# A change to a kernel

A Trainium2 kernel in raw Bass. Each change is traced through the code before it is run; then its result is given, and at the end why.

## The inputs

From the reference program:

~~~python
D_MODEL = 1024
BATCH = 1
SEQ = 1024
DEPTH = 1
CHUNK = 64
N_MIXERS = 3
N_HEADS = 16
HEAD_DIM = D_MODEL // N_HEADS
Q_BLOCK = 128
SG_CHUNK = 128
SG_WIDTH = D_MODEL
SG_GROUPS = 8
SG_GROUP_DIM = SG_WIDTH // SG_GROUPS
CONV_WIDTH = 31
D_FF = 4 * D_MODEL
N_A = (DEPTH + 2) // N_MIXERS
N_B = (DEPTH + 1) // N_MIXERS
N_C = DEPTH // N_MIXERS
EPS = 1e-6
D_MIX = D_MODEL
D_POOL = D_MIX // 4
POOL_WINDOWS = (2, 4, 8, 16)
N_POOL_GROUPS = len(POOL_WINDOWS)
POOL_GROUP = D_POOL // N_POOL_GROUPS
D_RWKV = D_MIX - D_POOL
HEAD_SIZE = 64
N_RWKV_HEADS = D_RWKV // HEAD_SIZE
D_DECAY_LORA = 64
D_AAA_LORA = 64
D_GATE_LORA = 128
D_RWKV_IN = 3 * D_RWKV + D_DECAY_LORA + D_AAA_LORA + D_GATE_LORA
D_IN = D_POOL + D_RWKV_IN
N_GROUPS = 4
EXPERTS_PER_GROUP = 8
N_EXPERTS = N_GROUPS * EXPERTS_PER_GROUP
TOP_K = 2
D_EXPERT = D_MODEL // 4
ROW_BLOCK = 128
LN_EPS = 1e-5
LNX_EPS = 64e-5
DEEPNORM_ALPHA = (2.0 * DEPTH) ** 0.25
DEEPNORM_BETA = (8.0 * DEPTH) ** -0.25
def setup_inputs(seed=0):
    out = dict(first_inputs(seed))
    for name, value in second_inputs(seed + 1).items():
        if name != "x":
            out[name + "_2"] = value
    return out
def setup_inputs(seed=0):
    import zlib
    import numpy as np
    out = dict(_drawn_inputs(seed))
    spreads = {}
    factors = {'norm_mix': 4.219,
     'fox_q_norm': 5.695,
     'fox_k_norm': 6.257,
     'a0_2': 4.622,
     'k_k_2': 23.644,
     'k_a_2': 3.193,
     'lnx_b_2': 28.92,
     'ln1_b_2': 3.768,
     'router_group_b_2': 4.998,
     'router_expert_b_2': 7.635,
     'ln2_b_2': 5.52,
     'w_up_2': 4.148,
     'lnx_g_2': 3.401}
    for name, (base, spread) in spreads.items():
        noise = np.random.default_rng([zlib.crc32(name.encode()), seed]).standard_normal(out[name].shape)
        drawn = base * np.exp(spread * noise) if base else spread * noise
        out[name] = __import__('jax').numpy.asarray(drawn.astype(out[name].dtype))
    for name, factor in factors.items():
        out[name] = (out[name] * factor).astype(out[name].dtype)
    return out
~~~

## The kernel

This version passes the check below. Parts that the changes do not touch are left out, as marked.

~~~python
from contextlib import ExitStack
import concourse.bass as bass
from concourse import mybir
F32 = mybir.dt.float32
BF16 = mybir.dt.bfloat16
I32 = mybir.dt.int32
U32 = mybir.dt.uint32
ALU = mybir.AluOpType
ACT = mybir.ActivationFunctionType
AX = mybir.AxisListType
P = 128
S = 1024
D = 1024
TT = S // P
# ... lines 15 to 18 left out
QKV = 3 * D
# ... lines 20 to 23 left out
    def __init__(self, nc, tag):
        self.nc, self.tag, self.stack = nc, tag, ExitStack()
# ... lines 26 to 30 left out
    def sb(self, name, shape, dt=F32):
        return self.stack.enter_context(self.nc.sbuf_tensor(f"{self.tag}_{name}", shape, dt))
    def ps(self, name, shape, dt=F32):
        return self.stack.enter_context(self.nc.psum_tensor(f"{self.tag}_{name}", shape, dt))
    def sem(self, name):
        handle = self.stack.enter_context(self.nc.semaphore(f"{self.tag}_{name}"))
        USED.append(handle)
        return handle
# ... lines 39 to 53 left out
    ident = scope.sb("ident", [P, P])
    ones = scope.sb("ones", [P, P])
    cumul = scope.sb("cumul", [P, P])
# ... lines 57 to 80 left out
        last = nc.tensor.matmul(pmod[:, m:m + 1], lhsT=acc[m // KT][:, (m % KT) * P:(m % KT + 1) * P],
                                rhs=ones[:, 0:1], start=True, stop=True)
# ... lines 83 to 100 left out
        acc = main[:, 0:2, 2 * D:3 * D]
        cols_in = s.sem("cols_in")
        x_in = [s.sem("x_in0"), s.sem("x_in1")]
# ... lines 104 to 209 left out
def stage_qkv(nc, hT, wf, fb, wf_in, w_qkv, qk_gain, main, sums, ss, f_rows, gates, norm, gain):
    CHUNKS = QKV // QN
# ... lines 212 to 223 left out
        ps = s.ps("ps", [P, 8, NB])
# ... lines 225 to 231 left out
        gain_in, mm, taken, part, squared, summed = (s.sem(n) for n in "gain_in mm taken part squared summed".split())
# ... lines 233 to 237 left out
        steps = [(c, i, name) for c in range(CHUNKS) for i in range(4) for name in order(i)]
# ... lines 239 to 362 left out
                def gather(c, i):
                    dve.wait_ge(taken, 4 * c + i + 1)
                    add(c, i, "c11", block_of(c, i, "c11"), "m2", first_copy)
                    add(c, i, "u2", u2, "m6", first_copy)
                    dve.wait_ge(part, part_at(c, i, "u2"))
                    if c < NORMED:
                        reduce_squares(c, i, "c11")
                    add(c, i, "u3", u3, "m7", u2)
                    add(c, i, "u4", u2, "m5", u2)
                    dve.wait_ge(part, part_at(c, i, "u3"))
                    add(c, i, "c22", block_of(c, i, "c22"), "m5", u3)
                    add(c, i, "c21", block_of(c, i, "c21"), "m4", u3)
                    if c < NORMED:
                        reduce_squares(c, i, "c22")
                        reduce_squares(c, i, "c21")
                    dve.wait_ge(part, part_at(c, i, "u4"))
                    add(c, i, "c12", block_of(c, i, "c12"), "m3", u2)
                    if c < NORMED:
                        reduce_squares(c, i, "c12")
                    dve.wait_ge(part, part_at(c, i, "c12"))
# ... lines 383 to 448 left out
    def __init__(self):
        self.at = {}
# ... lines 451 to 459 left out
        p, pos = g // TT, g % TT
# ... lines 461 to 476 left out
def stage_attention(nc, x, xres, qkv, norm, gain, tail, f_rows, w_ada, w_o, silu, ada_acc, ident, ident16, future16):
    first = attention_turns()
    with Scope(nc, "att") as s:
# ... lines 480 to 505 left out
        with nc.Block() as block:
# ... lines 507 to 530 left out
            def _(pe):
# ... lines 532 to 540 left out
                def scores(g):
# ... lines 542 to 544 left out
                    for c in range(parts_of(g)):
# ... lines 546 to 550 left out
                        for h in range(2):
                            hp = slice(h * HD, (h + 1) * HD)
                            ins = nc.tensor.matmul(score[:, 2 * (m % 2) + h, 0:n * P].rearrange("p (a b) -> p a b", b=P),
# ... lines 554 to 572 left out
                def with_v(g):
                    p, pos, i = g // TT, g % TT, tile_of(g)
# ... lines 575 to 596 left out
                for g in range(STEPS):
                    p, pos = g // TT, g % TT
# ... lines 599 to 614 left out
            def _(dve):
# ... lines 616 to 641 left out
                def out_rows(p, half):
# ... lines 643 to 661 left out
                for g in range(STEPS):
                    p, pos = g // TT, g % TT
# ... lines 664 to 682 left out
            def _(act):
# ... lines 684 to 702 left out
                def exps(g, h):
                    p, pos, i = g // TT, g % TT, tile_of(g)
# ... lines 705 to 713 left out
                for g in range(STEPS):
                    p, pos = g // TT, g % TT
# ... lines 716 to 752 left out
def finish_pass(nc, dve, C, gate, xres, t1, ended, base, copied):
    m1, m5, m6, m7, m2, m4, m3 = (C[:, i, :] for i in range(7))
    done = [0]
# ... lines 756 to 759 left out
    def row(c, t, n, from_step):
        cs = slice(n * NB, (n + 1) * NB)
        dve.wait_ge(ended, from_step)
        scaled = step(nc.vector.tensor_tensor(c, c, gate[:, cs], ALU.mult))
# ... lines 764 to 793 left out
def stage_out_mlp(nc, main, tail, early, w1, w2, w_head, xres, ada_acc, b_ada, cols, modc, gates, ones, ident):
# ... lines 795 to 799 left out
    with Scope(nc, "mlp") as s:
# ... lines 801 to 805 left out
        ps = s.ps("ps", [P, 8, NB])
# ... lines 807 to 823 left out
        mm, gated, added = s.sem("mm"), s.sem("gated"), s.sem("added")
        sq_done, var_ok, root, rstd_ok, xn_done, turned, h_taken = (
            s.sem(n) for n in "sq_done var_ok root rstd_ok xn_done turned h_taken".split())
        x_turned, x_taken, head_in = s.sem("x_turned"), s.sem("x_taken"), s.sem("head_in")
        w1_in = [s.sem(f"w1_in{n}") for n in range(2)]
        w2_in = [s.sem(f"w2_in{n}") for n in range(4)]
        up, down, taken, part, squared = s.sem("up"), s.sem("down"), s.sem("taken"), s.sem("part"), s.sem("squared")
# ... lines 831 to 854 left out
        def slot(j):
# ... lines 856 to 870 left out
        with nc.Block() as block:
# ... lines 872 to 912 left out
            def _(pe):
# ... lines 914 to 989 left out
                def down_product(g, j, name):
# ... lines 991 to 995 left out
                    T, S = down_sum[j % 2][0:3], down_sum[j % 2][3]
# ... lines 997 to 1118 left out
            def _(dve):
                def sums_of(n):
                    A11, A12, A21, A22 = (w1s[:, n % 2, k0:k0 + HK, f * P:(f + 1) * P]
                                          for f, k0 in ((0, 0), (0, HK), (1, 0), (1, HK)))
                    S = [sums[n % 2][:, i, :].rearrange("p (k f) -> p k f", k=HK) for i in range(4)]
# ... lines 1124 to 1156 left out
                def gather(n, j):
                    dve.wait_ge(taken, n + 1)
                    add(n, "u2", u2, "m6", first_copy)
                    dve.wait_ge(part, part_at(n, "u2"))
                    add(n, "u3", u3, "m7", u2)
                    add(n, "u4", u4, "m5", u2)
                    dve.wait_ge(part, part_at(n, "u3"))
                    add(n, "c22", c22, "m5", u3)
                    square(n, 2 * j + 1, QB, c22, "c22")
                    add(n, "c11", corner, "m2", first_copy)
                    square(n, 2 * j, 0, corner, "c11")
                    dve.wait_ge(squared, square_at(n, "c11"))
                    add(n, "c21", corner, "m4", u3)
                    square(n, 2 * j + 1, 0, corner, "c21")
                    dve.wait_ge(squared, square_at(n, "c21"))
                    add(n, "c12", corner, "m3", u4)
                    square(n, 2 * j, QB, corner, "c12")
                    dve.wait_ge(squared, square_at(n, "c12"))
                def down_sums(g, j, i, x):
                    at = FPAIRS * g + j
                    T, S = down_sum[j % 2][0:3], down_sum[j % 2][3]
# ... lines 1178 to 1291 left out
class Steps:
    def __init__(self, sem, names):
        self.sem, self.names = sem, names.split()
    def at(self, i, name):
        return i * len(self.names) + self.names.index(name) + 1
class Early:
    def __init__(self, scope, par_all):
        self.par_all = par_all
        self.ws = scope.sb("ws", [P, 3, KT, P])
        self.up = scope.sb("up", [P, 3, P])
        self.gains = scope.sb("gains", [P, PAIRS * P])
        self.cst = scope.sb("cst", [P, 4 + LEVELS + 1, WIN])
        self.head_of = scope.sb("head_of", [P, 2])
        self.keep = scope.sb("keep", [P, 2 * P])
def stage_pool(nc, main, tail, early, head_cols, pool_w, inv_count, lora_in, gate, xres, y_dram, ident, pre, A):
    PAD = 16
    LORA, POOLED = (3, 2), (1, 0)
    GROUP_ORDER = LORA + POOLED
    with Scope(nc, "pool") as s:
# ... lines 1311 to 1314 left out
        ps = s.ps("ps", [P, 8, NB])
        ws = early.rearrange("p (n k c) -> p n k c", n=4, k=KT)
# ... lines 1317 to 1319 left out
        acc = main[:, 6:8, 0:PAD + S]
# ... lines 1321 to 1323 left out
        mm, copied, cleared, ended = s.sem("mm"), s.sem("copied"), s.sem("cleared"), s.sem("ended")
        x_turned, x_taken, v, mapped, pooled, scaled, lora, bent = (
            s.sem(n) for n in "x_turned x_taken vector_step mapped pooled scaled lora bent".split())
        def place(half, n):
# ... lines 1328 to 1414 left out
                def done(ins):
                    step[0] += 1
                    ins.then_inc(v, 1)
                    dve.wait_ge(v, step[0])
# ... lines 1419 to 1460 left out
def stage_rwkv(nc, ps, main, tail, early, pre, w_rkv, lora_up, ln_rows, lora_in, w_mix, ident):
    UT = 2 * P
    UNITS = PAIRS * WPAIRS
    NW = UT // WIN
# ... lines 1465 to 1467 left out
    with Scope(nc, "rwkv") as s:
        ws, up, par_all, gains, cst, head_of, keep = pre.ws, pre.up, pre.par_all, pre.gains, pre.cst, pre.head_of, pre.keep
        xT, mixT = main[:, :, 2 * D:3 * D], main[:, :, 0:D]
# ... lines 1471 to 1533 left out
        def rows(e):
# ... lines 1535 to 1544 left out
        def each_unit(eng, body, around_last=None):
# ... lines 1546 to 1553 left out
        with nc.Block() as block:
# ... lines 1555 to 1917 left out
            def _(dve):
                tt, ts, stt = nc.vector.tensor_tensor, nc.vector.tensor_scalar, nc.vector.scalar_tensor_tensor
# ... lines 1920 to 1926 left out
                def body(q, col, new_pair, prev, win, nxt):
# ... lines 1928 to 1943 left out
                    def get(steps, unit, name, exists):
                        if exists:
                            wait(dve, steps, unit, name)
# ... lines 1947 to 2066 left out
def layer_norm_steps(nc, dve, src, stats, mv, g_row, b_row, n, done, root_ready, rooted):
# ... lines 2068 to 2072 left out
    done(nc.vector.reciprocal(mv[:, 2:3], mv[:, 2:3]))
# ... lines 2074 to 2076 left out
GROUPS = 4
PER_GROUP = 8
EXPERTS = GROUPS * PER_GROUP
D_EXP = D // 4
LOGITS = GROUPS + EXPERTS
MAX_MORE = S // P - 1
OVERFLOW = 2 * S // P - 1
BLOCKS = EXPERTS + OVERFLOW
# ... lines 2085 to 2106 stand in the diff
        ei = s.sb("ei", [P, 2, TT])
# ... lines 2108 to 2133 stand in the diff
                sp.dma_start(wr[:], w_router).then_inc(c_in, 16)
                sp.dma_start(br[:], b_router.partition_broadcast(P)).then_inc(c_in, 16)
                sp.dma_start(cnt[:], counts_in.partition_broadcast(P)).then_inc(c_in, 16)
                for n in range(AHEAD):
                    sp.dma_start(gu[n], w_gu[n]).then_inc(g_in, 16)
                    sp.dma_start(dn[n], w_d[n]).then_inc(g_in, 16)
                for t in range(TT):
                    sp.wait_ge(h_ready, t + 1)
                    sp.dma_start(h_dram[t * P:(t + 1) * P, :], hres[:, t, :]).then_inc(h_out, 16)
                sp.wait_ge(h_out, 16 * TT)
                sp.wait_ge(g_in, 32 * AHEAD)
            @block.tensor
            def _(pe):
# ... lines 2147 to 2151 left out
                def turn(t):
                    pe.wait_ge(h_ready, t + 1)
                    if t:
                        pe.wait_ge(taken, 2 * t)
# ... lines 2156 to 2159 left out
                def logits(t):
                    pe.wait_ge(taken, 2 * t + 2)
# ... lines 2162 to 2167 left out
                def count(t):
# ... lines 2169 to 2172 left out
                    last = nc.tensor.matmul(out, lhsT=cumul[:], rhs=both[:, t, :], start=True, stop=(t == 0))
                    if t:
                        last = nc.tensor.matmul(out, lhsT=ones[:], rhs=sums[:, t, :], start=False, stop=True)
                    if t == TT - 1:
# ... lines 2177 to 2182 stand in the diff
                        pe.wait_ge(mm_taken, t - 1)
                    mix(t, 0, range(KT))
                    mix(t, 1, range(0, 4))
                    turn(t - 1)
                    mix(t, 1, range(4, KT)).then_inc(mm, 1)
# ... lines 2188 to 2204 stand in the diff
                    act.wait_ge(turned, t + 1)
                    if t >= 2:
                        act.wait_ge(logit, t - 1)
                    for c in range(2):
                        nc.scalar.copy(hT[:, t % 2, 4 * c:4 * c + 4, :],
                                       ps[:, 4 + c, :].rearrange("p (k t) -> p k t", k=4)).then_inc(taken, 1)
# ... lines 2211 to 2216 left out
                act.wait_ge(exp_in, 2)
                nc.scalar.activation(gx[:], gx[:], ACT.Exp).then_inc(exps, 1)
                nc.scalar.activation(soft[:, 0, :], soft[:, 0, :], ACT.Exp).then_inc(exps, 1)
                act.wait_ge(exps, 2)
# ... lines 2221 to 2226 stand in the diff
                tt, ts, stt, red, ttr = (nc.vector.tensor_tensor, nc.vector.tensor_scalar, nc.vector.scalar_tensor_tensor,
                                         nc.vector.tensor_reduce, nc.vector.tensor_tensor_reduce)
                def done(ins):
                    step[0] += 1
                    ins.then_inc(v, 1)
                    dve.wait_ge(v, step[0])
                def normalise(t):
                    b = 2 * (t % 2)
                    h = hres[:, t, :]
                    dve.wait_ge(mm, t + 1)
# ... lines 2237 to 2240 left out
                    dve.sem_inc(h_ready, 1)
# ... lines 2242 to 2246 left out
                iota_g, iota_e, iota_p = cnt[:, IG:IG + GROUPS], cnt[:, IE:IE + EXPERTS], cnt[:, IOTA:IOTA + P]
                limits = cnt[:, IJ:IJ + MAX_MORE]
                def route(t):
# ... lines 2250 to 2252 left out
                    gl, el = lg[:, t, 0:GROUPS], lg[:, t, GROUPS:]
                    first_max(gl, iota_g, g4[:, 0, :], top[:, t, 0:1], top[:, t, 3:4], g4[:, 1, :])
                    done(ts(gx[:, t, :], gl, top[:, t, 0:1], None, ALU.subtract))
                    by_group = em[:].rearrange("p (g e) -> p g e", g=GROUPS)
                    done(tt(by_group, el.rearrange("p (g e) -> p g e", g=GROUPS),
                            g4[:, 1, :].unsqueeze(2).to_broadcast([P, GROUPS, PER_GROUP]), ALU.mult))
                    done(ts(g4[:, 2, :], g4[:, 1, :], -1.0, FAR, ALU.add, ALU.mult))
                    done(tt(by_group, by_group, g4[:, 2, :].unsqueeze(2).to_broadcast([P, GROUPS, PER_GROUP]), ALU.add))
                    first_max(em[:], iota_e, e32[:], top[:, t, 1:2], ei[:, 0, t:t + 1], oh[:, 0, t, :])
                    done(stt(out=em[:], in0=oh[:, 0, t, :], scalar=-3.0 * FAR, in1=em[:], op0=ALU.mult, op1=ALU.add))
# ... lines 2263 to 2281 stand in the diff
                done(nc.vector.memset(row[:, 2, :], 1.0))
                for t in range(TT):
                    normalise(t)
# ... lines 2285 to 2287 left out
                        route(t - 1)
                    if t >= 2:
                        find_slot(t - 2)
# ... lines 2291 to 2297 stand in the diff
                done(red(row[:, 1, :], more[:], AX.X, ALU.add))
# ... lines 2299 to 2307 stand in the diff
                done(tt(blk[:, 0], blk[:, 0], turns[:], ALU.add))
                done(tt(blk[:, 0], blk[:, 0], ei[:], ALU.subtract))
# ... lines 2310 to 2336 stand in the diff
        idx = s.sb("idx", [P, NW], I32)
        xT = s.sb("xT", [P, 2, KT, P])
        sil = s.sb("sil", [P, 2, D_EXP])
        hid = s.sb("hid", [P, 2, D_EXP])
        hT = s.sb("hT", [P, 2, 2, P])
        y = s.sb("y", [P, 2, D])
# ... lines 2343 to 2348 stand in the diff
        class Ring:
            pass
        pipe, more = Ring(), Ring()
        for ring, tag in ((pipe, "p"), (more, "o")):
# ... lines 2353 to 2359 stand in the diff
        r_in, g_in = s.sem("r_in"), [s.sem(f"g_in{n}") for n in range(RING)]
        weighed, scaled, summed, added, centre, squared, rooted, inverse, shifted, ready, stored = (s.sem(n) for n in (
# ... lines 2362 to 2367 stand in the diff
            def _(sp):
                def load(b, n):
                    sp.dma_start(gu[n], w_gu[b]).then_inc(w_in[n], 16)
                    sp.dma_start(dn[n], w_d[b]).then_inc(w_in[n], 16)
# ... lines 2372 to 2375 left out
                for n in range(2):
                    sp.dma_start(rows[:, n, :], ln_rows[n].partition_broadcast(P)).then_inc(r_in, 16)
                for n in range(2):
                    sp.sem_inc(w_in[n], 32)
                    sp.wait_ge(x_in[n], 16)
# ... lines 2381 to 2391 left out
                with sp.Fori(0, OVERFLOW) as b:
                    with sp.If(b < n_over):
                        e = sp.value_load(over[0:1, bass.ds(b, 1)], min_val=0, max_val=EXPERTS - 1)
                        sp.wait_ge(more.downed, b + 1)
                        sp.dma_start(gu[0], w_gu[e]).then_inc(o_w_in, 16)
                        sp.dma_start(dn[0], w_d[e]).then_inc(o_w_in, 16)
# ... lines 2398 to 2401 left out
                        sp.sem_inc(o_stored, 1)
                for t in range(TT):
                    sp.wait_ge(ready, t + 1)
                    sp.dma_start(out_rows[t * P:(t + 1) * P, :], hres[:, t, :]).then_inc(stored, 16)
                sp.wait_ge(stored, 16 * TT)
            @block.gpsimd
# ... lines 2408 to 2420 stand in the diff
                        pool.sem_inc(gate, 1)
                        gather(NW * j + n, n, bass.ds(NW * j + n, 1))
                pool.wait_ge(pipe.x_turned, EXPERTS)
                n_over = number_of_overflow(pool)
# ... lines 2425 to 2430 stand in the diff
                        pool.sem_inc(gate, 1)
                        nc.gpsimd.indirect_dma_start(out=xg[:, 0, :], out_offset=None, in_=h_dram,
                                                     in_offset=bass.IndirectOffsetOnAxis(ap=idx[:, 0:1], axis=0)
                                                     ).then_inc(o_x_in, 16)
                        pool.wait_ge(o_y_out, 16 * b + 16)
                        pool.sem_inc(gate, 1)
                for n in range(2):
                    pool.wait_ge(y_out[n], 16 * (EXPERTS // 2 + 1))
                pool.sem_inc(gate, 1)
                for t in range(TT):
                    if t >= RING:
                        pool.wait_ge(summed, t - RING + 1)
                    for c in range(2):
                        nc.gpsimd.indirect_dma_start(out=yg[:, t % RING, c, :], out_offset=None, in_=y_dram,
                                                     in_offset=bass.IndirectOffsetOnAxis(ap=dest[:, c, t:t + 1], axis=0)
                                                     ).then_inc(g_in[t % RING], 16)
            @block.tensor
            def _(pe):
# ... lines 2449 to 2468 left out
                def p_turn_x(b, n, turn):
                    pe.wait_ge(x_in[n], 16 * turn)
                    pe.wait_ge(pipe.x_taken, b + 1)
                    turn_x(pipe, b, n)
                def p_up(b, n, turn):
                    pe.wait_ge(w_in[n], 32 * turn)
                    pe.wait_ge(pipe.x_taken, b + 2)
# ... lines 2476 to 2495 left out
                pe.sem_inc(pipe.gated, 2)
                pe.sem_inc(pipe.h_turned, 2)
                pe.sem_inc(pipe.downed, 2)
                pe.sem_inc(more.downed, 1)
                pe.sem_inc(more.x_turned, 1)
# ... lines 2501 to 2510 left out
                for b in range(EXPERTS - NW, EXPERTS):
                    if b + 1 < EXPERTS:
                        p_up(b + 1, (b + 1) % NW, EXPERTS // NW)
                    p_turn_h(b, b % NW)
# ... lines 2515 to 2526 stand in the diff
                        up(more, b, 0)
                        pe.wait_ge(more.hidden, b + 1)
                        turn_h(more, b, 0)
# ... lines 2530 to 2535 stand in the diff
            def _(act):
                def take_x(ring, b, n):
                    nc.scalar.copy(xT[:, n % 2, :, :].rearrange("p a b -> p (a b)"),
                                   px[:].rearrange("p a b -> p (a b)")).then_inc(ring.x_taken, 1)
# ... lines 2540 to 2555 left out
                act.sem_inc(pipe.x_taken, 1)
                act.sem_inc(pipe.y_taken_a, 1)
# ... lines 2558 to 2592 left out
            def _(dve):
# ... lines 2594 to 2613 left out
                def finish(t):
                    dve.wait_ge(rooted, t + 1)
                    nc.vector.reciprocal(mv[:, t, 3:4], mv[:, t, 3:4]).then_inc(inverse, 1)
                    dve.wait_ge(inverse, t + 1)
# ... lines 2618 to 2623 stand in the diff
                nc.vector.memset(eps[:], LN_EPS).then_inc(scaled, 1)
                for t in range(TT):
                    nc.vector.tensor_scalar(hres[:, t, :], hres[:, t, :], ALPHA, None, ALU.mult).then_inc(scaled, 1)
                dve.sem_inc(pipe.hidden, 2)
                dve.sem_inc(pipe.h_taken, 2)
                dve.sem_inc(pipe.y_taken_v, 1)
                dve.sem_inc(y_out[0], 16)
                dve.sem_inc(y_out[1], 16)
                dve.sem_inc(o_stored, 1)
# ... lines 2633 to 2638 left out
                        p_take_y(b, n, 2 * j + n // 2 + 1)
                for b in range(EXPERTS - NW, EXPERTS):
                    if b + 1 < EXPERTS:
# ... lines 2642 to 2647 stand in the diff
                    with dve.If(b < n_over):
                        dve.wait_ge(more.silu, b + 1)
                        hidden(more, b, 0)
# ... lines 2651 to 2657 left out
                for t in range(TT):
                    dve.wait_ge(summed, t + 1)
                    nc.vector.tensor_tensor_reduce(out=hres[:, t, :], in0=ps[:, 2 * (t % RING):2 * (t % RING) + 2, :].rearrange("p a b -> p (a b)"),
# ... lines 2661 to 2665 left out
                    if t >= 2:
                        dve.wait_ge(ready, t - 1)
# ... lines 2668 to 2672 left out
                dve.wait_ge(ready, TT)
def first_program(nc, A, scope, xres, f_rows, consts):
    ident, ones, cumul, ident16, future16 = consts
    main = scope.sb("main", [P, TT, QKV])
    gates = scope.sb("gates", [P, 2, D])
# ... lines 2678 to 2691 left out
    early = scope.sb("early", [P, 8 * NB])
    stage_out_mlp(nc, main, tail, early[:], A["w1"], A["w2"], A["w_head"], xres, ada_acc, A["b_ada"], cols, modc, gates, ones, ident)
    return main, tail, early[:], gates, norm[:]
def second_program(nc, A, scope, main, tail, early, gates, norm, xres, h_dram, y_dram, out_rows, consts):
    ident, ones, cumul = consts[:3]
    with Scope(nc, "mixing") as x:
        with Scope(nc, "pre") as p:
            pre = Early(p, norm.rearrange("p t h -> p (t h)")[:, 0:PAIRS * WPAIRS * NPAR])
            stage_pool(nc, main, tail, early, A["head_cols"], A["pool_w"], A["inv_count"], gates, gates[:, 1, :], xres, y_dram, ident, pre, A)
            ps = x.ps("ps", [P, 8, NB])
            stage_rwkv(nc, ps, main, tail, early, pre, A["w_rkv"], A["lora_up"], A["ln1"], gates, A["w_mix"], ident)
        dest = scope.sb("dest", [P, 2, TT], I32)
# ... lines 2704 to 2717 stand in the diff
    k, m = w.shape
    return w.reshape(k // P, P, m // n, n).transpose(2, 1, 0, 3)
def layouts_second(np, I):
# ... lines 2721 to 2724 left out
    head = np.concatenate([pool, rw[:, 3 * dr:]], axis=1)
# ... lines 2726 to 2757 left out
def layouts_third(np, I):
    gu = np.concatenate([I["exp_gate_2"][0], I["exp_up_2"][0]], axis=2)
    counts = np.concatenate([np.arange(GROUPS), np.arange(EXPERTS), np.arange(OVERFLOW), P * np.arange(1, MAX_MORE + 1),
# ... lines 2761 to 2785 left out
def kernel(**inputs):
# ... lines 2787 to 2789 left out
    I = {k: np.asarray(v) for k, v in inputs.items()}
    L = {**layouts_first(np, I), **layouts_second(np, I), **layouts_third(np, I)}
    nc = _bacc.Bacc("TRN2", target_bir_lowering=False, num_devices=1)
    arrays, A = {}, {}
    for name, a in L.items():
        a = np.ascontiguousarray(a)
        arrays[f"in_{name}"] = a
        A[name] = nc.dram_tensor(f"in_{name}", a.shape, mybir.dt.from_np(a.dtype), kind="ExternalInput").ap()
    out = nc.dram_tensor("out_0", (1, S, D), F32, kind="ExternalOutput").ap()
    h_rows = nc.dram_tensor("h_rows", (S, D), F32, kind="Internal").ap()
    f_rows = nc.dram_tensor("f_rows", (HEADS, S), F32, kind="Internal").ap()
    y_rows = nc.dram_tensor("y_rows", (ROWS, D), F32, kind="Internal").ap()
    USED.clear()
    with Scope(nc, "all") as g:
        consts = constants(nc, g)
        xres = g.sb("xres", [P, TT, D])
        main, tail, early, gates, norm = first_program(nc, A, g, xres, f_rows, consts)
# ... lines 2807 to 2810 left out
~~~

## The check

Each version is built for the chip and then run in the instruction-level simulator with its race detector on. The run must end, and the outputs must be finite and agree with the reference within bounds. A version can fail by a data race, a semaphore race, a deadlock, NaN or inf, wrong values, a read of memory that it has not written, or a refusal by the build. The simulator fills memory that was never written with NaN and refuses most reads of bytes that still belong to an earlier tile.

## Change 1, to the kernel above

~~~diff
--- before.py
+++ after.py
@@ -2085,22 +2085,34 @@
 ROWS = BLOCKS * P
 FAR = 1e30
 IOTA = GROUPS + EXPERTS + OVERFLOW + MAX_MORE
-def stage_mix_route(nc, ps, mixT, ws, rows, hres, h_dram, w_router, b_router, counts_in, dest, wgt, over, tok_of_row, w_gu, w_d, gu, dn,
+class Routing:
+    def __init__(self, scope):
+        self.cnt = scope.sb("cnt", [P, IOTA + P])
+        self.top = scope.sb("top", [P, TT, 4])
+        self.gx = scope.sb("gx", [P, TT, GROUPS])
+        self.soft = scope.sb("soft", [P, 4, TT])
+        self.tok = scope.sb("tok", [P, TT])
+        self.row = scope.sb("row", [P, 6, EXPERTS])
+        self.place = scope.sb("place", [P, 2, TT])
+        self.blk = scope.sb("blk", [P, 4, 2, TT])
+        self.in_more = scope.sb("in_more", [P, 2, TT, OVERFLOW])
+        self.ob = scope.sb("ob", [P, OVERFLOW + 1])
+        self.x_in = [scope.sem(f"x_in{n}") for n in range(4)]
+def stage_mix_route(nc, ps, mixT, ws, rows, hres, h_dram, w_router, b_router, counts_in, dest, tok_of_row, routing, xg, w_gu, w_d, gu, dn,
                     ones, cumul, ident):
     IG, IE, IB, IJ = 0, GROUPS, GROUPS + EXPERTS, GROUPS + EXPERTS + OVERFLOW
     AHEAD = 2
+    cnt, top, gx, soft, tok = routing.cnt, routing.top, routing.gx, routing.soft, routing.tok
+    row, place, blk, x_in = routing.row, routing.place, routing.blk, routing.x_in
     with Scope(nc, "mixr") as s:
         stats = s.sb("stats", [P, 2, 6])
         mv = s.sb("mv", [P, 3])
         hT = s.sb("hT", [P, 2, KT, P])
         wr = s.sb("wr", [P, KT, LOGITS])
         br = s.sb("br", [P, LOGITS])
-        cnt = s.sb("cnt", [P, IOTA + P])
         lg = s.sb("lg", [P, TT, LOGITS])
-        top = s.sb("top", [P, TT, 4])
         own = s.sb("own", [P, TT])
         g4 = s.sb("g4", [P, 3, GROUPS])
-        gx = s.sb("gx", [P, TT, GROUPS])
         em = s.sb("em", [P, EXPERTS])
         e32 = s.sb("e32", [P, EXPERTS])
         oh = s.sb("oh", [P, 2, TT, EXPERTS])
@@ -2108,26 +2120,23 @@
         both = s.sb("both", [P, TT, EXPERTS])
         sums = s.sb("sums", [P, TT + 1, EXPERTS])
         pos = s.sb("pos", [P, 2, TT])
-        past = s.sb("past", [P, 2, MAX_MORE])
+        past = s.sb("past", [P, 2, TT, MAX_MORE])
         turns = s.sb("turns", [P, 2, TT])
-        place = s.sb("place", [P, 2, TT])
-        slot = s.sb("slot", [P, 2, TT, P])
+        slot = s.sb("slot", [P, 2, 2, P])
+        toh = s.sb("toh", [P, 2, TT, EXPERTS])
         base = s.sb("base", [P, 2 * TT, EXPERTS])
-        blk = s.sb("blk", [P, 4, 2, TT])
-        in_blk = s.sb("in_blk", [P, 2 * TT, BLOCKS])
-        row = s.sb("row", [P, 6, EXPERTS])
         more = s.sb("more", [P, EXPERTS, MAX_MORE])
-        ble = s.sb("ble", [P, OVERFLOW, EXPERTS])
-        ob = s.sb("ob", [P, OVERFLOW + 1])
-        soft = s.sb("soft", [P, 4, TT])
         toki = s.sb("toki", [P, TT], I32)
-        tok = s.sb("tok", [P, TT])
         c_in, g_in = s.sem("c_in"), s.sem("g_in")
         mm, mm_taken, v, root_ready, rooted, h_ready, h_out = (s.sem(n) for n in
                                                                "mm mm_taken vector_step root_ready rooted h_ready h_out".split())
         turned, taken, logit, lg_taken, both_ready, counted, pos_taken, total = (
             s.sem(n) for n in "turned taken logit lg_taken both_ready counted pos_taken total".split())
-        exp_in, exps, blocked, found, ready, tok_ready = (s.sem(n) for n in "exp_in exps blocked found ready tok_ready".split())
+        exp_in, exps, slotted, found, ready, tok_ready = (s.sem(n) for n in "exp_in exps slotted found ready tok_ready".split())
+        rows_known, slotted_half = s.sem("rows_known"), s.sem("slotted_half")
+        acc = s.sb("acc", [P, EXPERTS])
+        def rows_at(t):
+            return ps[:, 4, 0:EXPERTS] if t >= TT - 2 else ps[:, 7, (TT + 1) * EXPERTS:(TT + 2) * EXPERTS]
         with nc.Block() as block:
             @block.sync
             def _(sp):
@@ -2177,6 +2186,14 @@
                         last = nc.tensor.matmul(ps[:, 7, TT * EXPERTS:(TT + 1) * EXPERTS], lhsT=ones[:], rhs=sums[:, TT, :],
                                                 start=True, stop=True)
                     last.then_inc(counted, 1)
+                def first_rows(t):
+                    pe.wait_ge(slotted, t + 1)
+                    if t >= TT - 2:
+                        pe.wait_ge(taken, 2 * TT)
+                    for c in range(2):
+                        last = nc.tensor.matmul(rows_at(t), lhsT=slot[:, c, t % 2, :], rhs=toh[:, c, t, :],
+                                                start=(c == 0 and t != TT - 1), stop=(c == 1 and t != TT - 2))
+                    last.then_inc(found, 1)
                 pe.sem_inc(mm, 1)
                 for t in range(1, TT):
                     if t >= 2:
@@ -2188,17 +2205,17 @@
                     if t == 1:
                         pe.wait_ge(c_in, 48)
                     logits(t - 1)
+                    if t >= 3:
+                        first_rows(t - 3)
                     if t >= 2:
                         count(t - 2)
                 turn(TT - 1)
                 logits(TT - 1)
+                first_rows(TT - 3)
                 count(TT - 2)
                 count(TT - 1)
-                pe.wait_ge(blocked, 1)
-                for n in range(2 * TT):
-                    last = nc.tensor.matmul(ps[:, 6, 0:BLOCKS], lhsT=slot[:, n // TT, n % TT, :], rhs=in_blk[:, n, :],
-                                            start=(n == 0), stop=(n == 2 * TT - 1))
-                last.then_inc(found, 1)
+                first_rows(TT - 2)
+                first_rows(TT - 1)
             @block.scalar
             def _(act):
                 def take(t):
@@ -2221,6 +2238,13 @@
             @block.gpsimd
             def _(pool):
                 nc.gpsimd.iota(toki[:], pattern=[[P, TT]], base=0, channel_multiplier=1).then_inc(tok_ready, 1)
+                pool.wait_ge(mm, TT)
+                pool.wait_ge(h_out, 16 * TT)
+                pool.wait_ge(rows_known, 1)
+                for n in range(len(x_in)):
+                    nc.gpsimd.indirect_dma_start(out=xg[:, n, :], out_offset=None, in_=h_dram,
+                                                 in_offset=bass.IndirectOffsetOnAxis(ap=tok_of_row[:, n:n + 1], axis=0)
+                                                 ).then_inc(x_in[n], 16)
             @block.vector
             def _(dve):
                 step = [0]
@@ -2263,19 +2287,26 @@
                     first_max(em[:], iota_e, e32[:], top[:, t, 2:3], ei[:, 1, t:t + 1], oh[:, 1, t, :])
                     done(tt(both[:, t, :], oh[:, 0, t, :], oh[:, 1, t, :], ALU.add))
                     tt(sums[:, t + 1, :], sums[:, t, :], both[:, t, :], ALU.add).then_inc(both_ready, 1)
+                    done(tt(toh[:, :, t, :], oh[:, :, t, :], tok[:, t:t + 1].unsqueeze(2).to_broadcast([P, 2, EXPERTS]), ALU.mult))
                 def find_slot(t):
                     dve.wait_ge(both_ready, TT if t == TT - 1 else t + 1)
                     dve.wait_ge(counted, t + 1)
+                    if 0 < t < TT - 1:
+                        dve.wait_ge(found, t)
+                        if t == 1:
+                            done(nc.vector.tensor_copy(acc[:], rows_at(t - 1)))
+                        else:
+                            done(tt(acc[:], acc[:], rows_at(t - 1), ALU.add))
                     for c in range(2):
                         ttr(out=e32[:], in0=oh[:, c, t, :], in1=ps[:, 7, t * EXPERTS:(t + 1) * EXPERTS], scale=1.0, scalar=-1.0,
                             op0=ALU.mult, op1=ALU.add, accum_out=pos[:, c, t:t + 1]).then_inc(pos_taken, 1)
                         dve.wait_ge(pos_taken, 2 * t + c + 1)
-                    done(tt(past[:], pos[:, :, t:t + 1].to_broadcast([P, 2, MAX_MORE]),
-                            limits.unsqueeze(1).to_broadcast([P, 2, MAX_MORE]), ALU.is_ge))
-                    done(red(turns[:, :, t], past[:], AX.X, ALU.add))
-                    done(stt(out=place[:, :, t], in0=turns[:, :, t], scalar=-float(P), in1=pos[:, :, t], op0=ALU.mult, op1=ALU.add))
+                    if t >= 2:
+                        dve.wait_ge(found, t - 1)
                     for c in range(2):
-                        done(ts(slot[:, c, t, :], iota_p, place[:, c, t:t + 1], tok[:, t:t + 1], ALU.is_equal, ALU.mult))
+                        ts(slot[:, c, t % 2, :], iota_p, pos[:, c, t:t + 1], None, ALU.is_equal).then_inc(slotted_half, 1)
+                    dve.wait_ge(slotted_half, 2 * t + 2)
+                    dve.sem_inc(slotted, 1)
                 dve.wait_ge(tok_ready, 1)
                 done(nc.vector.tensor_copy(tok[:], toki[:]))
                 done(nc.vector.memset(sums[:, 0, :], 0.0))
@@ -2291,7 +2322,10 @@
                 route(TT - 1)
                 tt(soft[:, 0, :], top[:, :, 2], top[:, :, 1], ALU.subtract).then_inc(exp_in, 2)
                 find_slot(TT - 2)
-                dve.wait_ge(counted, TT)
+                find_slot(TT - 1)
+                dve.wait_ge(found, TT)
+                done(tt(acc[:], acc[:], rows_at(TT - 1), ALU.add))
+                nc.vector.tensor_copy(tok_of_row[:, 0:EXPERTS], acc[:]).then_inc(rows_known, 1)
                 done(nc.vector.tensor_copy(row[:, 0, :], ps[:, 7, TT * EXPERTS:(TT + 1) * EXPERTS]))
                 done(tt(more[:], row[:, 0, :].unsqueeze(2).to_broadcast([P, EXPERTS, MAX_MORE]),
                         limits.unsqueeze(1).to_broadcast([P, EXPERTS, MAX_MORE]), ALU.is_gt))
@@ -2299,9 +2333,12 @@
                 done(nc.vector.tensor_tensor_scan(row[:, 3, :], row[:, 2, :], row[:, 1, :], 0.0, ALU.mult, ALU.add))
                 done(tt(row[:, 4, :], row[:, 3, :], row[:, 1, :], ALU.subtract))
                 done(ts(row[:, 5, :], row[:, 4, :], float(EXPERTS - 1), None, ALU.add))
-                find_slot(TT - 1)
                 def flat(a):
                     return a.rearrange("p c t -> p (c t)")
+                done(tt(past[:].rearrange("p c t m -> p (c t) m"), flat(pos[:]).unsqueeze(2).to_broadcast([P, 2 * TT, MAX_MORE]),
+                        limits.unsqueeze(1).to_broadcast([P, 2 * TT, MAX_MORE]), ALU.is_ge))
+                done(red(flat(turns[:]), past[:].rearrange("p c t m -> p (c t) m"), AX.X, ALU.add))
+                done(stt(out=place[:], in0=turns[:], scalar=-float(P), in1=pos[:], op0=ALU.mult, op1=ALU.add))
                 done(tt(base[:], oh[:].rearrange("p c t e -> p (c t) e"), row[:, 5, :].unsqueeze(1).to_broadcast([P, 2 * TT, EXPERTS]),
                         ALU.mult))
                 done(red(flat(blk[:, 0]), base[:], AX.X, ALU.add))
@@ -2310,27 +2347,13 @@
                 done(ts(blk[:, 1], turns[:], 0.5, None, ALU.is_gt))
                 done(tt(blk[:, 0], blk[:, 0], blk[:, 1], ALU.mult))
                 done(tt(blk[:, 2], blk[:, 0], ei[:], ALU.add))
-                tt(in_blk[:], flat(blk[:, 2]).unsqueeze(2).to_broadcast([P, 2 * TT, BLOCKS]),
-                   iota_p[:, 0:BLOCKS].unsqueeze(1).to_broadcast([P, 2 * TT, BLOCKS]), ALU.is_equal).then_inc(blocked, 1)
                 done(stt(out=blk[:, 3], in0=blk[:, 2], scalar=float(P), in1=place[:], op0=ALU.mult, op1=ALU.add))
                 nc.vector.tensor_copy(dest[:], blk[:, 3]).then_inc(ready, 1)
-                done(tt(ble[:], row[:, 3, :].unsqueeze(1).to_broadcast([P, OVERFLOW, EXPERTS]),
-                        cnt[:, IB:IB + OVERFLOW].unsqueeze(2).to_broadcast([P, OVERFLOW, EXPERTS]), ALU.is_le))
-                done(red(ob[:, 0:OVERFLOW], ble[:], AX.X, ALU.add))
-                done(ts(ob[:, 0:OVERFLOW], ob[:, 0:OVERFLOW], float(EXPERTS - 1), None, ALU.min))
-                done(nc.vector.tensor_copy(ob[:, OVERFLOW:], row[:, 3, EXPERTS - 1:]))
-                nc.vector.tensor_copy(over[:], ob[0:1, :]).then_inc(ready, 1)
+                dve.wait_ge(ready, 1)
+                dve.wait_ge(rows_known, 1)
                 dve.wait_ge(exps, 2)
-                done(red(soft[:, 1, :], gx[:], AX.X, ALU.add))
-                done(ts(soft[:, 2, :], soft[:, 0, :], 1.0, None, ALU.add))
-                done(tt(soft[:, 1, :], soft[:, 1, :], soft[:, 2, :], ALU.mult))
-                done(nc.vector.reciprocal(wgt[:, 0, :], soft[:, 1, :]))
-                tt(wgt[:, 1, :], wgt[:, 0, :], soft[:, 0, :], ALU.mult).then_inc(ready, 1)
-                dve.wait_ge(found, 1)
-                nc.vector.tensor_copy(tok_of_row[:], ps[:, 6, 0:BLOCKS]).then_inc(ready, 1)
-                dve.wait_ge(ready, 4)
-def stage_experts_combine(nc, h_dram, w_gu, w_d, gu, dn, xg, over, tok_of_row, y_dram, room, rows, diag, hres, dest, wgt, ln_rows, out_rows,
-                          ident):
+def stage_experts_combine(nc, h_dram, w_gu, w_d, gu, dn, xg, over, tok_of_row, routing, y_dram, room, rows, diag, hres, dest, wgt, ln_rows,
+                          out_rows, ident):
     NW = 4
     RING = 4
     with Scope(nc, "ex") as s:
@@ -2343,6 +2366,9 @@
         yg = room.rearrange("p (r c) d -> p r c d", c=2)
         mv = s.sb("mv", [P, TT, 4])
         eps = s.sb("eps", [P, 1])
+        place_of = s.sb("place_of", [P, 2 * TT, P])
+        ble = s.sb("ble", [P, OVERFLOW, EXPERTS])
+        cnt, row, blk, soft, gx, in_more, ob = (routing.cnt, routing.row, routing.blk, routing.soft, routing.gx, routing.in_more, routing.ob)
         ps = s.ps("ps", [P, 2 * RING, NB])
         px, pg, ph, py = (ps[:, 2 * n:2 * n + 2, :] for n in range(4))
         names = "x_turned x_taken gated silu hidden h_turned h_taken downed y_taken_a y_taken_v"
@@ -2353,7 +2379,9 @@
             (ring.x_turned, ring.x_taken, ring.gated, ring.silu, ring.hidden, ring.h_turned, ring.h_taken, ring.downed,
              ring.y_taken_a, ring.y_taken_v) = (s.sem(f"{tag}_{n}") for n in names.split())
         w_in = [s.sem(f"w_in{n}") for n in range(NW)]
-        x_in = [s.sem(f"x_in{n}") for n in range(NW)]
+        x_in = routing.x_in
+        placed, listed, o_found, o_rows, late, over_known = (s.sem(n) for n in (
+            "placed listed o_found o_rows late over_known".split()))
         y_out = [s.sem("y_out0"), s.sem("y_out1")]
         idx_ready, gate = s.sem("idx_ready"), s.sem("pool_gate")
         o_w_in, o_x_in, o_y_out, o_idx, o_stored = (s.sem(n) for n in "o_w_in o_x_in o_y_out o_idx o_stored".split())
@@ -2362,6 +2390,7 @@
             "weighed scaled summed added centre squared rooted inverse shifted ready stored".split()))
         y_rows = y_dram.rearrange("(b p) d -> b p d", p=P)
         def number_of_overflow(eng):
+            eng.wait_ge(over_known, 1)
             return eng.value_load(over[0:1, OVERFLOW:OVERFLOW + 1], min_val=0, max_val=OVERFLOW)
         with nc.Block() as block:
             @block.sync
@@ -2408,13 +2437,14 @@
             def _(pool):
                 def gather(b, n, index):
                     nc.gpsimd.tensor_copy(idx[:, n:n + 1], tok_of_row[:, index]).then_inc(idx_ready, 1)
-                    pool.wait_ge(idx_ready, b + 1)
+                    pool.wait_ge(idx_ready, b - NW + 1)
                     pool.sem_inc(gate, 1)
                     nc.gpsimd.indirect_dma_start(out=xg[:, n, :], out_offset=None, in_=h_dram,
                                                  in_offset=bass.IndirectOffsetOnAxis(ap=idx[:, n:n + 1], axis=0)
                                                  ).then_inc(x_in[n], 16)
-                for n in range(NW):
-                    gather(n, n, slice(n, n + 1))
+                for n in range(2 * TT):
+                    nc.gpsimd.tensor_scalar(place_of[:, n, :], cnt[:, IOTA:IOTA + P], routing.place[:, n // TT, n % TT:n % TT + 1], None,
+                                            ALU.is_equal).then_inc(placed, 1)
                 with pool.Fori(1, EXPERTS // NW) as j:
                     for n in range(NW):
                         pool.wait_ge(pipe.x_turned, NW * j + n - NW + 1)
@@ -2425,6 +2455,7 @@
                 with pool.Fori(0, OVERFLOW) as b:
                     with pool.If(b < n_over):
                         pool.wait_ge(more.x_turned, b + 1)
+                        pool.wait_ge(o_rows, 1)
                         pool.sem_inc(gate, 1)
                         nc.gpsimd.tensor_copy(idx[:, 0:1], tok_of_row[:, bass.ds(b + EXPERTS, 1)]).then_inc(o_idx, 1)
                         pool.wait_ge(o_idx, b + 1)
@@ -2515,12 +2546,20 @@
                     if b + 2 < EXPERTS:
                         p_turn_x(b + 2, (b + 2) % NW, EXPERTS // NW)
                     p_down(b, b % NW)
+                pe.wait_ge(pipe.x_taken, EXPERTS + 1)
+                pe.wait_ge(placed, 2 * TT)
+                pe.wait_ge(listed, 1)
+                for n in range(2 * TT):
+                    last = nc.tensor.matmul(px[:, 0, 0:OVERFLOW], lhsT=place_of[:, n, :], rhs=in_more[:, n // TT, n % TT, :],
+                                            start=(n == 0), stop=(n == 2 * TT - 1))
+                last.then_inc(o_found, 1)
                 pe.wait_ge(pipe.y_taken_a, EXPERTS + 1)
                 pe.wait_ge(pipe.y_taken_v, EXPERTS + 1)
                 n_over = number_of_overflow(pe)
                 with pe.Fori(0, OVERFLOW) as b:
                     with pe.If(b < n_over):
                         pe.wait_ge(o_x_in, 16 * b + 16)
+                        pe.wait_ge(o_rows, 1)
                         turn_x(more, b, 0)
                         pe.wait_ge(o_w_in, 32 * b + 32)
                         pe.wait_ge(more.x_taken, b + 1)
@@ -2530,6 +2569,7 @@
                         pe.wait_ge(more.h_taken, b + 1)
                         down(more, b, 0)
                 pe.wait_ge(weighed, 2 * TT)
+                pe.wait_ge(o_rows, 1)
                 for t in range(TT):
                     weigh_rows(t)
             @block.scalar
@@ -2618,6 +2658,31 @@
                     dve.wait_ge(shifted, t + 1)
                     nc.vector.scalar_tensor_tensor(out=hres[:, t, :], in0=y[:, t % 2, :], scalar=mv[:, t, 3:4], in1=rows[:, 1, :],
                                                    op0=ALU.mult, op1=ALU.add).then_inc(ready, 1)
+                steps = [0]
+                def done(ins):
+                    steps[0] += 1
+                    ins.then_inc(late, 1)
+                    dve.wait_ge(late, steps[0])
+                tt, ts, red = nc.vector.tensor_tensor, nc.vector.tensor_scalar, nc.vector.tensor_reduce
+                done(tt(ble[:], row[:, 3, :].unsqueeze(1).to_broadcast([P, OVERFLOW, EXPERTS]),
+                        cnt[:, GROUPS + EXPERTS:GROUPS + EXPERTS + OVERFLOW].unsqueeze(2).to_broadcast([P, OVERFLOW, EXPERTS]), ALU.is_le))
+                done(red(ob[:, 0:OVERFLOW], ble[:], AX.X, ALU.add))
+                done(ts(ob[:, 0:OVERFLOW], ob[:, 0:OVERFLOW], float(EXPERTS - 1), None, ALU.min))
+                done(nc.vector.tensor_copy(ob[:, OVERFLOW:], row[:, 3, EXPERTS - 1:]))
+                nc.vector.tensor_copy(over[:], ob[0:1, :]).then_inc(over_known, 1)
+                in_all = in_more[:].rearrange("p c t b -> p (c t) b")
+                done(tt(in_all, blk[:, 2].rearrange("p c t -> p (c t)").unsqueeze(2).to_broadcast([P, 2 * TT, OVERFLOW]),
+                        cnt[:, IOTA + EXPERTS:IOTA + BLOCKS].unsqueeze(1).to_broadcast([P, 2 * TT, OVERFLOW]), ALU.is_equal))
+                for c in range(2):
+                    last = tt(in_more[:, c], in_more[:, c], routing.tok[:].unsqueeze(2).to_broadcast([P, TT, OVERFLOW]), ALU.mult)
+                    if c == 0:
+                        done(last)
+                last.then_inc(listed, 1)
+                done(red(soft[:, 1, :], gx[:], AX.X, ALU.add))
+                done(ts(soft[:, 2, :], soft[:, 0, :], 1.0, None, ALU.add))
+                done(tt(soft[:, 1, :], soft[:, 1, :], soft[:, 2, :], ALU.mult))
+                done(nc.vector.reciprocal(wgt[:, 0, :], soft[:, 1, :]))
+                done(tt(wgt[:, 1, :], wgt[:, 0, :], soft[:, 0, :], ALU.mult))
                 for t in range(TT):
                     for c in range(2):
                         nc.vector.tensor_scalar(diag[:, c, t, :], ident[:], wgt[:, c, t:t + 1], None, ALU.mult).then_inc(weighed, 1)
@@ -2642,6 +2707,8 @@
                         p_hidden(b + 1, b + 1)
                     p_take_h(b, b)
                     p_take_y(b, b, b // 2 + 1)
+                dve.wait_ge(o_found, 1)
+                nc.vector.tensor_copy(tok_of_row[:, EXPERTS:BLOCKS], px[:, 0, 0:OVERFLOW]).then_inc(o_rows, 1)
                 dve.wait_ge(y_out[0], 16 * (EXPERTS // 2 + 1))
                 n_over = number_of_overflow(dve)
                 with dve.Fori(0, OVERFLOW) as b:
@@ -2704,14 +2771,15 @@
         wgt = scope.sb("wgt", [P, 2, TT])
         over = scope.sb("over", [1, OVERFLOW + 1], I32)
         tok_of_row = scope.sb("tok_of_row", [P, BLOCKS], I32)
+        routing = Routing(scope)
         own = early.rearrange("p (n f d) -> p n f d", n=2, f=2)
         gu = [main[:, :, c:c + NB] for c in (2 * D, 2 * D + NB, D, D + NB)]
         dn = [own[:, 0], own[:, 1], main[:, 0:2, 0:D], main[:, 2:4, 0:D]]
-        stage_mix_route(nc, ps, main[:, :, 0:D], main[:, :, D:2 * D], gates, xres, h_dram, A["w_router"], A["b_router"], A["counts"], dest, wgt,
-                        over, tok_of_row, A["w_gu"], A["w_d"], gu, dn, ones, cumul, ident)
+        stage_mix_route(nc, ps, main[:, :, 0:D], main[:, :, D:2 * D], gates, xres, h_dram, A["w_router"], A["b_router"], A["counts"], dest,
+                        tok_of_row, routing, main[:, 4:8, 0:D], A["w_gu"], A["w_d"], gu, dn, ones, cumul, ident)
     diag = tail[:, 0:2 * D].rearrange("p (c t n) -> p c t n", c=2, t=TT)
-    stage_experts_combine(nc, h_dram, A["w_gu"], A["w_d"], gu, dn, main[:, 4:8, 0:D], over, tok_of_row, y_dram, main[:, :, 2 * D:3 * D],
-                          gates, diag, xres, dest, wgt, A["ln2"], out_rows, ident)
+    stage_experts_combine(nc, h_dram, A["w_gu"], A["w_d"], gu, dn, main[:, 4:8, 0:D], over, tok_of_row, routing, y_dram,
+                          main[:, :, 2 * D:3 * D], gates, diag, xres, dest, wgt, A["ln2"], out_rows, ident)
 def col(v):
     return v.reshape(-1, P).T
 def chunks(w, n):
~~~

### Trace

1. The diff in order.
 - A new `Routing` class in scope `all` holds cnt, top, gx, soft, tok, row, place, blk, in_more, ob and four `x_in` semaphores.
 - `mixr` drops in_blk and ble, shrinks `slot` to 2 slots, grows `past`, and adds `toh`, `acc`, `slotted`, `slotted_half`, `rows_known` and `rows_at`.
 - PE: `first_rows(t)` writes bank 7 columns 288:320, or bank 4 columns 0:32 for t = 6, 7. The 16-matmul bank 6 block goes.
 - Pool: four gathers into `xg` move into mixr.
 - DVE: `toh` is added in `route`, `find_slot` is rewritten, and `past`/`turns`/`place` are batched. The over, wgt and in_blk work leaves.
 - Experts: place_of, ble and six semaphores are added. Over, weights and the overflow list are computed here, and tok_of_row columns 32:47 are written late. The calls are rewired.

2. Arithmetic of the first blocks. `slot[:, c, t % 2, :]` is 1 where `iota_p == pos`, so a pos of 128 or more matches nothing. `toh` is `oh * tok`. The product slot.T @ toh puts the token number at [pos, expert], which is the old content of columns 0..31. Shapes: `toh[:, :, t, :]` is [P,2,32] and `tok[:, t:t+1].unsqueeze(2)` is [P,1,1] broadcast to it. The fp32 output is 32 columns wide. Token numbers up to 1023 went through a PE product before as well, in the other operand.

3. Does `acc` collect each t once? find_slot(1) copies rows_at(0). find_slot(2..6) add rows_at(1..5), and find_slot(0) and find_slot(7) add none. The tail waits `found` 8 and adds rows_at(7). For t = 6, c = 0 has start=True and c = 1 has False; for t = 7 both are False. Bank 4 therefore holds the sum of 6 and 7, and all eight are in.

4. Do the `start=True` matmuls in bank 7 harm an open sum? For t up to 5, first_rows opens and finishes its pair before count(t+1) issues, and count finishes its own pair too. The Trainium skill's PSUM page says that first_mm clears bits and leaves the data, and no bank 7 group is open when another starts. In bank 4, nothing on PE comes between first_rows(6) and first_rows(7). The sums hold.

5. Overwrite of bank 7 columns 288:320, and bank conflicts. At PE trip t the order is logits(t-1), first_rows(t-3), count(t-2). first_rows(t-3) waits `slotted` t-2, raised at the end of find_slot(t-3), after its reads of rows_at(t-4) and of the count. find_slot(t-2) waits `counted` t-1 and, from t = 3 on, `found` t-2, so both PE groups have completed. At t = 3: first_rows(0) needs slotted 1, count(1) raises counted to 2, and find_slot(1) reads. PE's next bank 7 writer, first_rows(1), needs slotted 2. The printed loop closes it.

6. Tail: PE runs first_rows(5), count(6), count(7), first_rows(6), first_rows(7). Can count(7) write bank 7 while find_slot(6) reads rows_at(5)? The opening waits of `count` are left out. The pos reads of find_slot(6) faced the same count(7) before, and `pos_taken` exists for them. If count(7) waits on `pos_taken` 14, the new read is covered, because it finishes by `done` before the pos reads. This rests on an unprinted line.

7. Bank 4 for first_rows(6): ACT copies banks 4 and 5 after each turn. The line `pe.wait_ge(taken, 2 * TT)` needs all 16 copies, and the last turn(7) has been issued by then. DVE reads bank 4 only after `found` 8, when PE is finished.

8. Slot reuse: find_slot(t) writes slot t % 2 after `found` t-1, which is first_rows(t-2). For t = 7 that is found 6 = first_rows(5). `slotted_half` reaches 2t+2 with two increments per call, and the sem_inc follows that wait, so `slotted` follows completed writes. `toh` was waited through `v` in the earlier route(t).

9. Cycle check in mixr. find_slot(t) needs count(t), which follows first_rows(t-1), which needs find_slot(t-1), earlier on DVE. In the tail find_slot(6) needs first_rows(5) (slotted 6) and count(6). find_slot(7) needs count(7) (both_ready 8 from route(7)) and found 6. first_rows(7) needs slotted 8, and then `found` 8 is met. No cycle.

10. Early gathers. The destination `main[:, 4:8, 0:D]` is half of mixT, read by `mix`. `mm` gets 1 from `pe.sem_inc` and 7 from trips 1..7, so `mm` 8 means the last mix has completed. gu[0], gu[1], dn[0] and dn[1], loaded here, lie in columns 2D..3D and in `early`. h_dram is whole after `h_out` 128. The indices come from `tok_of_row[:, 0:EXPERTS]` with `rows_known`. The offset is a [P,1] slice, as with `dest`. Completion goes to `x_in[n]`, which outlives mixr, and PE waits 16 before reading.

11. Later gathers start at b = 4, and `idx_ready` b-4+1 = 1 agrees with the first copy. Last is b = 31, value 28, from 28 copies. xg[n] is rewritten only after x_turned b-3. x_in[n] totals 8*16, as the waits 16*turn expect.

12. Batched routing: pos is complete after find_slot(7). [P,16,7] broadcasts match `past` flattened. `turns` and `place` come before blk. `row[:, 0]` is read from bank 7 after counted 8, which find_slot(7) waited for. `ready` has one increment and a wait for 1.

13. Overflow list. in_more compares blk[:, 2] with iota values 32..46 and multiplies by tok. c = 0 is waited by `done` and c = 1 raises `listed`. `placed` gets 16 increments on Pool, in SBUF only. PE waits x_taken 33, which is the initial 1 plus 32, so px is free. Place lies in 0..127, so rows land as before. DVE copies px after `o_found`. Could PE overwrite px first? turn_x(more) and weigh_rows both follow `pe.wait_ge(o_rows, 1)`, and Pool waits `o_rows` before reading columns from 32 on.

14. Does DVE's wait for `o_found` hang? It follows its last p_take_y, and PE signals after its last p_down, needing only ACT's x copies, Pool's placed and DVE's early listed. All of these come earlier.

15. `over` is written after `done` steps, and each `number_of_overflow` waits `over_known`. cnt, row, gx and soft stay allocated in `all`. DVE waited exps 2 before leaving mixr, so soft[:, 0] holds the exponential. wgt is finished by `done` before diag.

16. Space. Routing takes 744+128+128+128+32+768+64+256+960+64 = 3272 bytes. Experts adds 8192+1920 and stands near 36 KB with Routing, against about 34 KB that mixr used before. The whole total cannot be formed, since tail and norm are unprinted; growth over that older peak is about 2 KB.

17. Weighing: no printed line yields a fault. The riskiest new access is the gather into mixT inside mixr, closed by `pool.wait_ge(mm, TT)` with `h_out` and `rows_known`. Second is the bank 7 read of rows_at(5) beside count(7), which hangs on an unprinted wait. The forecast is a pass, with a bank conflict as the main remaining doubt.

Verdict before the run: it passes the check (chance of passing: 80 in 100).

### Result

The version passed the check. It also gave the right result on a Trainium2 chip.

## Why change 1 passed

A near version failed with a data race:

~~~text
PsumBankConflict: PSUM bank conflict (core 0): PE WRITE(ex_ps) and the earlier DVE READ(ex_ps) both use PSUM bank 0, partitions 0-31, and nothing orders them: the earlier instruction is DVE instruction #4170 and engine PE is only synchronized with DVE instructions through #4169.
Prior Instruction I-28192 : DVE TensorCopy wait:S[ex_o_found]>=1 out=[dt.int32@all_tok_of_row_set+32:[[47, 128], [1, 15]]] in=[dt.float32@ex_ps_set:[[4096, 128], [1, 15]]]  update:S[ex_o_rows]++1
[cut]
~~~

From that version to this one:

~~~diff
--- before.py
+++ after.py
@@ -2570,4 +2570,5 @@
                         down(more, b, 0)
                 pe.wait_ge(weighed, 2 * TT)
+                pe.wait_ge(o_rows, 1)
                 for t in range(TT):
                     weigh_rows(t)
~~~

The easiest place to break is PSUM bank 0 at the end of the expert loop. The change moves the overflow list there: PE accumulates it into `px[:, 0, 0:OVERFLOW]`, and DVE copies it out with `.then_inc(o_rows, 1)`. `px` is `ps[:, 0:2, :]`, which output row tile 0 uses again through `ps[:, 2 * (t % RING):2 * (t % RING) + 2, :]`.

PE's earlier wait, `pe.wait_ge(weighed, 2 * TT)`, covers only DVE work issued before that copy. The `o_rows` wait inside `pe.If(b < n_over)` runs only when there is an overflow block. The unconditional `pe.wait_ge(o_rows, 1)` before `weigh_rows(t)` therefore orders the copy on every path.

The near version lacks exactly that line. Its message names the DVE TensorCopy that waits `ex_o_found` and updates `ex_o_rows`, and a PE write to the same bank 0, partitions 0-31, with PE synchronized only through DVE #4169 while the copy is #4170. The PE write is likely the first `weigh_rows`, since the message does not name that instruction.

The rule, from the message and the Trainium skill's PSUM page, is that two engines on one bank and quadrant need an order between them.

The trace in hindsight. The forecast was right. Step 13 decided it: it asked whether PE could overwrite px first and closed it with `pe.wait_ge(o_rows, 1)` before both `turn_x(more)` and `weigh_rows`. The weighing named the early gather and bank 7 as riskier, while the near version's run broke at bank 0. Step 6 rested on the left-out opening waits of `count`; the pass settles for the simulator that count(7) and the read of rows_at(5) are ordered, though the line stays unseen. Step 16 could not form the whole space total; the build shows that it fits.

To carry over. When late work borrows a PSUM bank that a following stage reuses, check that the next writer is ordered on every path behind the read that empties it; a wait inside a runtime `If` does not order it when the `If` is not taken, and a wait on a semaphore raised only by earlier work of the same reader does not order it.
